# Software-pipelined evacuation in the first Strassen group of the FFN: deferred PSUM reads, look-ahead operand sums, and group 0 moved under manual scheduling

A Trainium2 kernel in Tile, reviewed for correctness before it was run.

## The reference

~~~python
import jax, jax.numpy as jnp
from jax import lax
import numpy as np
D_MODEL = 1024
BATCH = 1
SEQ = 1024
DEPTH = 1
N_ATT_HEADS = 8
ATT_HEAD_DIM = 64
ATT_WIDTH = N_ATT_HEADS * ATT_HEAD_DIM
KV_LATENT = 128
IDX_HEADS = 4
IDX_DIM = 64
TOPK_MAX = 256
Q_BLOCK = 128
N_MLP_GROUPS = 8
MLP_GROUP_DIM = 64
MLP_WIDTH = N_MLP_GROUPS * MLP_GROUP_DIM
CHUNK = 128
MIX_WIDTH = ATT_WIDTH + MLP_WIDTH
D_FF = 2816
DEEPNORM_ALPHA = float((2 * DEPTH) ** 0.25)
DEEPNORM_BETA = float((8 * DEPTH) ** -0.25)
LN_EPS = 1e-5
IN_COLS = ATT_WIDTH + KV_LATENT + IDX_HEADS * IDX_DIM + IDX_DIM + IDX_HEADS + 2 * MLP_WIDTH
SPLITS = tuple(np.cumsum([ATT_WIDTH, KV_LATENT, IDX_HEADS * IDX_DIM, IDX_DIM, IDX_HEADS]).tolist())
kernel_name = "hybrid_dsa_gmlp_macaron_deepnorm"
def _layernorm(x, g, b):
    xf = x.astype(jnp.float32)
    mu = jnp.mean(xf, axis=-1, keepdims=True)
    var = jnp.mean(jnp.square(xf - mu), axis=-1, keepdims=True)
    y = (xf - mu) * lax.rsqrt(var + LN_EPS)
    return (y * g.astype(jnp.float32) + b.astype(jnp.float32)).astype(x.dtype)
def _rmsnorm(x, g):
    xf = x.astype(jnp.float32)
    y = xf * lax.rsqrt(jnp.mean(jnp.square(xf), axis=-1, keepdims=True) + LN_EPS)
    return (y * g.astype(jnp.float32)).astype(x.dtype)
def _swiglu(x, w1, w3, w2):
    return (jax.nn.silu(x @ w1) * (x @ w3)) @ w2
def _sparse_attention(q, c, qi, ki, wi, w_uk, w_uv, topk):
    B, L = q.shape[0], q.shape[1]
    q_abs = jnp.einsum('blhd,hcd->blhc', q, w_uk) * (ATT_HEAD_DIM ** -0.5)
    wi_s = wi.astype(jnp.float32) * (IDX_HEADS ** -0.5)
    ki_f = ki.astype(jnp.float32)
    key_pos = jnp.arange(L)
    def block(i):
        start = i * Q_BLOCK
        qa = lax.dynamic_slice_in_dim(q_abs, start, Q_BLOCK, axis=1)
        qib = lax.dynamic_slice_in_dim(qi, start, Q_BLOCK, axis=1)
        wib = lax.dynamic_slice_in_dim(wi_s, start, Q_BLOCK, axis=1)
        t = start + jnp.arange(Q_BLOCK)
        causal = key_pos[None, :] <= t[:, None]
        logit = jnp.einsum('bqhd,bsd->bqhs', qib.astype(jnp.float32), ki_f) * (IDX_DIM ** -0.5)
        score = jnp.einsum('bqh,bqhs->bqs', wib, jax.nn.relu(logit))
        score = jnp.where(causal[None], score, -jnp.inf)
        _, sel = lax.top_k(score, topk)
        c_sel = jax.vmap(lambda cb, ib: cb[ib])(c, sel)
        valid = sel <= t[None, :, None]
        sc = jnp.einsum('bqhc,bqkc->bqhk', qa.astype(jnp.float32), c_sel.astype(jnp.float32))
        sc = jnp.where(valid[:, :, None, :], sc, -jnp.inf)
        p = jax.nn.softmax(sc, axis=-1).astype(c.dtype)
        o_lat = jnp.einsum('bqhk,bqkc->bqhc', p, c_sel)
        return jnp.einsum('bqhc,hcd->bqhd', o_lat, w_uv)
    out = lax.map(block, jnp.arange(L // Q_BLOCK))
    return out.transpose(1, 0, 2, 3, 4).reshape(B, L, ATT_WIDTH)
def _chunked_gmlp(z, gln_g, gln_b, ws, bs):
    B, L = z.shape[0], z.shape[1]
    z = jax.nn.gelu(z)
    u, v = jnp.split(z, 2, axis=-1)
    v = _layernorm(v, gln_g, gln_b)
    v = v.reshape(B, L // CHUNK, CHUNK, N_MLP_GROUPS, MLP_GROUP_DIM)
    tri = jnp.tril(jnp.ones((CHUNK, CHUNK), dtype=bool))
    ws_c = jnp.where(tri[None], ws, jnp.zeros_like(ws))
    sv = jnp.einsum('gts,bnsgd->bntgd', ws_c, v) + bs.T[None, None, :, :, None]
    return u * sv.reshape(B, L, MLP_WIDTH)
def _mixer(h, w_in, kv_norm_g, w_uk, w_uv, gln_g, gln_b, ws, bs, w_out, topk):
    B, L, _ = h.shape
    proj = h @ w_in
    q, c, qi, ki, wi, z = jnp.split(proj, SPLITS, axis=-1)
    q = q.reshape(B, L, N_ATT_HEADS, ATT_HEAD_DIM)
    c = _rmsnorm(c, kv_norm_g)
    qi = qi.reshape(B, L, IDX_HEADS, IDX_DIM)
    att = _sparse_attention(q, c, qi, ki, wi, w_uk, w_uv, topk)
    gm = _chunked_gmlp(z, gln_g, gln_b, ws, bs)
    return jnp.concatenate([att, gm], axis=-1) @ w_out
def setup_inputs(seed: int = 0) -> dict:
    key = jax.random.key(seed)
    ks = jax.random.split(key, 24)
    f32 = jnp.float32
    def nrm(k, shape, scale):
        return jax.random.normal(k, shape, f32) * scale
    def gain(k, shape):
        return 1.0 + 0.01 * jax.random.normal(k, shape, f32)
    L_ = DEPTH
    return {
        "x": jax.random.normal(ks[0], (BATCH, SEQ, D_MODEL), f32),
        "ffn1_w1": nrm(ks[1], (L_, D_MODEL, D_FF), D_MODEL ** -0.5),
        "ffn1_w3": nrm(ks[2], (L_, D_MODEL, D_FF), D_MODEL ** -0.5),
        "ffn1_w2": nrm(ks[3], (L_, D_FF, D_MODEL), DEEPNORM_BETA * D_FF ** -0.5),
        "ln1_g": gain(ks[4], (L_, D_MODEL)),
        "ln1_b": nrm(ks[5], (L_, D_MODEL), 0.01),
        "w_in": nrm(ks[6], (L_, D_MODEL, IN_COLS), D_MODEL ** -0.5),
        "kv_norm_g": gain(ks[7], (L_, KV_LATENT)),
        "w_uk": nrm(ks[8], (L_, N_ATT_HEADS, KV_LATENT, ATT_HEAD_DIM), KV_LATENT ** -0.5),
        "w_uv": nrm(ks[9], (L_, N_ATT_HEADS, KV_LATENT, ATT_HEAD_DIM), DEEPNORM_BETA * KV_LATENT ** -0.5),
        "gmlp_ln_g": gain(ks[10], (L_, MLP_WIDTH)),
        "gmlp_ln_b": nrm(ks[11], (L_, MLP_WIDTH), 0.01),
        "gmlp_ws": nrm(ks[12], (L_, N_MLP_GROUPS, CHUNK, CHUNK), 0.5 * CHUNK ** -0.5),
        "gmlp_bs": gain(ks[13], (L_, N_MLP_GROUPS, CHUNK)),
        "w_out": nrm(ks[14], (L_, MIX_WIDTH, D_MODEL), DEEPNORM_BETA * MIX_WIDTH ** -0.5),
        "ln2_g": gain(ks[15], (L_, D_MODEL)),
        "ln2_b": nrm(ks[16], (L_, D_MODEL), 0.01),
        "ffn2_w1": nrm(ks[17], (L_, D_MODEL, D_FF), D_MODEL ** -0.5),
        "ffn2_w3": nrm(ks[18], (L_, D_MODEL, D_FF), D_MODEL ** -0.5),
        "ffn2_w2": nrm(ks[19], (L_, D_FF, D_MODEL), DEEPNORM_BETA * D_FF ** -0.5),
        "ln3_g": gain(ks[20], (L_, D_MODEL)),
        "ln3_b": nrm(ks[21], (L_, D_MODEL), 0.01),
    }
def reference(x, ffn1_w1, ffn1_w3, ffn1_w2, ln1_g, ln1_b, w_in, kv_norm_g, w_uk, w_uv,
              gmlp_ln_g, gmlp_ln_b, gmlp_ws, gmlp_bs, w_out, ln2_g, ln2_b,
              ffn2_w1, ffn2_w3, ffn2_w2, ln3_g, ln3_b):
    L = x.shape[1]
    topk = min(TOPK_MAX, L // 4)
    for l in range(DEPTH):
        x = _layernorm(DEEPNORM_ALPHA * x + 0.5 * _swiglu(x, ffn1_w1[l], ffn1_w3[l], ffn1_w2[l]),
                       ln1_g[l], ln1_b[l])
        m = _mixer(x, w_in[l], kv_norm_g[l], w_uk[l], w_uv[l], gmlp_ln_g[l], gmlp_ln_b[l],
                   gmlp_ws[l], gmlp_bs[l], w_out[l], topk)
        x = _layernorm(DEEPNORM_ALPHA * x + m, ln2_g[l], ln2_b[l])
        x = _layernorm(DEEPNORM_ALPHA * x + 0.5 * _swiglu(x, ffn2_w1[l], ffn2_w3[l], ffn2_w2[l]),
                       ln3_g[l], ln3_b[l])
    return x
_first_inputs = setup_inputs
def setup_inputs(seed=0):
    import zlib
    import numpy as np
    out = dict(_first_inputs(seed))
    spreads = {}
    factors = {'ln1_g': 5.562,
     'ln1_b': 5.116,
     'kv_norm_g': 47.356,
     'gmlp_ln_g': 64.0,
     'gmlp_ln_b': 64.0,
     'gmlp_bs': 44.023,
     'ln2_g': 26.398,
     'ln2_b': 25.997,
     'ln3_g': 35.149,
     'ln3_b': 32.42}
    for name, (base, spread) in spreads.items():
        noise = np.random.default_rng([zlib.crc32(name.encode()), seed]).standard_normal(out[name].shape)
        drawn = base * np.exp(spread * noise) if base else spread * noise
        out[name] = __import__('jax').numpy.asarray(drawn.astype(out[name].dtype))
    for name, factor in factors.items():
        out[name] = (out[name] * factor).astype(out[name].dtype)
    return out
_narrow_inputs = setup_inputs
def setup_inputs(seed=0):
    out = dict(_narrow_inputs(seed))
    wider = {'gmlp_ln_g': 9.99,
     'gmlp_ln_b': 10.02,
     'gmlp_bs': 5.24,
     'ln2_g': 4.62,
     'ln2_b': 4.68,
     'ln3_g': 6.66,
     'ln3_b': 6.7}
    for name, times in wider.items():
        mean = out[name].mean()
        out[name] = (mean + times * (out[name] - mean)).astype(out[name].dtype)
    return out
_drawn_inputs = setup_inputs
def setup_inputs(seed=0):
    import zlib
    import numpy as np
    out = dict(_drawn_inputs(seed))
    spreads = {}
    factors = {}
    for name, (base, spread) in spreads.items():
        noise = np.random.default_rng([zlib.crc32(name.encode()), seed]).standard_normal(out[name].shape)
        drawn = base * np.exp(spread * noise) if base else spread * noise
        out[name] = __import__('jax').numpy.asarray(drawn.astype(out[name].dtype))
    for name, factor in factors.items():
        out[name] = (out[name] * factor).astype(out[name].dtype)
    return out
~~~

## The kernel before

This version passed the check below.

Parts that the change does not touch are left out, as marked.

~~~python
from contextlib import ExitStack
import concourse.bass as bass
import concourse.tile as tile
from concourse import mybir
from concourse.masks import make_identity
F32 = mybir.dt.float32
F32R = mybir.dt.float32r
I32 = mybir.dt.int32
BF16 = mybir.dt.bfloat16
I8 = mybir.dt.int8
AF = mybir.ActivationFunctionType
ALU = mybir.AluOpType
AX = mybir.AxisListType
PAR = {'NP': 21, 'NW': 2, 'NB': 15, 'P0': 3, 'B': [0, 0, 0, 0, 0, 0, 0, 2], 'C': [0, 1, 0, 0, 0, 0, 1, 0], 'Q': [6, 0, 0, 1], 'W': [1, 4, 1, 3, 3, 4, 0, 0], 'A': [3, 0, 4, 3, 2, 3, 0, 5, 2, 0, 3, 1, 0, 1, 0, 2], 'L': 3, 'PN': [1, 1, 1, 1], 'E': 4, 'O': [0, 1, 2, 3], 'AQ': 4, 'D4': 2, 'M7': 2, 'NK': [2, 4, 6, 8], 'AK': 5, 'TP': 0, 'CUT': [384, 0, 512, 256], 'LS': 12, 'LX': 5, 'LP': 5, 'LE': [0, 0, 1, 1, 1, 0, 1], 'SE': 0, 'TE': 1, 'HE': 0, 'W2S': 0, 'W2L': 0, 'HL': 0, 'CV': 1, 'WO': 11, 'S6': 1, 'WJ': 8, 'HJ': 8, 'EO': 1, 'EN': 1, 'PX': [1, 2, 2], 'SI': 1, 'FG': 6, 'XR': [0, 2, 0, 0, 0, 1, 0, 1], 'QA': [0, 0, 0, 1, 0, 0, 0, 1, 0, 1, 0, 0, 0, 0, 0, 0], 'HT': 3, 'KO': [7, 5, 4, 6], 'K1': [1, 1], 'K1B': [4], 'K2': [2], 'K2B': [], 'S1': 1, 'LG': [1, 1, 0, 0, 1, 0, 1, 1, 1, 1, 0, 1, 1, 1], 'XV': [0, 1, 1, 0, 0, 0, 1]}
P = 128
T = 1024
D = 1024
KD = D // P
NT = T // P
HALF = 512
DFF = 2816
NF = DFF // P
NH = 8
EPS = 1e-5
BIG = float(2 ** 100)
ALPHA = float(2 ** 0.25)
N_PAGES = PAR["NP"]
N_W = PAR["NW"]
N_BIG = PAR["NB"]
EARLY = 4
class Net:
    def __init__(self, ctx, nc, tc, ins, out):
        self.nc, self.tc, self.ins, self.out = nc, tc, ins, out
        pool = lambda name, **kw: ctx.enter_context(tc.tile_pool(name=name, **kw))
# ... lines 35 to 40 left out
        self.ident = self.const.tile([P, P], F32, tag="ident", name="ident")
        make_identity(nc, self.ident)
        self.mhalf = self.const.tile([P, NT], F32, tag="mhalf", name="mhalf")
        nc.gpsimd.memset(self.mhalf, -0.5)
    def large(self, s, shape, dt=F32R):
        return self.work.tile(list(shape), dt, tag="big", bufs=N_BIG, name=self.name(s))
# ... lines 47 to 49 left out
    def page(self, s, shape=(P, 1024), dt=F32):
        return self.work.tile(list(shape), dt, tag="page", bufs=N_PAGES, name=self.name(s))
# ... lines 52 to 54 left out
    def raw(self, s, shape=(P, 1024)):
        return self.work.tile(list(shape), F32, tag="w", bufs=N_W, name=self.name(s))
    def small(self, s, w):
        return self.work.tile([P, w], F32, tag=f"s{w}", bufs=16 if w == 1 else 6, name=self.name(s))
    def marks(self, engine, n):
        return self.work.tile([P, 1024], I8, tag=engine, bufs=1, name=self.name(engine))[:, :n]
    def bank(self, s):
        return self.psum.tile([P, HALF], F32, tag="one", bufs=4, name=self.name(s))
    def banks(self, s):
        return self.psum.tile([P, 2 * HALF], F32, tag="two", bufs=2, name=self.name(s))
    def split(self, src, hi, lo, eng=None):
        nc = self.nc
        nc.scalar.activation(hi, src, AF.Copy)
        (eng or nc.vector).tensor_tensor(lo, src, hi.bitcast(F32), ALU.subtract)
    def split_far(self, ps, hi, lo):
        nc = self.nc
# ... lines 71 to 73 left out
        nc.scalar.activation(hi, t, AF.Copy)
        nc.gpsimd.tensor_tensor(lo, t, hi.bitcast(F32), ALU.subtract)
    def load_w(self, src, s, shape=(P, 1024), eng=None, page=False):
        raw = self.raw(s, shape)
        self.nc.sync.dma_start(raw, src)
        if page:
            hi, lo = self.page(s + "h", shape, F32R), self.page(s + "l", shape, F32R)
        else:
            hi, lo = self.both(s, shape)
        self.split(raw, hi, lo, eng)
# ... lines 84 to 106 left out
    def layernorm(self, dst, src, g, b, cut=0):
# ... lines 108 to 115 left out
        self.rsqrt(rs, mv[:, 1:2], EPS)
        if cut:
            nm = self.small("nm", 1)
            V.scalar_tensor_tensor(nm, mv[:, 0:1], -1.0, rs, ALU.mult, ALU.mult)
            s = slice(0, cut)
            nc.scalar.activation(dst[:, s], src[:, s], AF.Identity, bias=nm, scale=rs)
            nc.gpsimd.tensor_tensor(dst[:, s], dst[:, s], g[:, s], ALU.mult)
            nc.gpsimd.tensor_tensor(dst[:, s], dst[:, s], b[:, s], ALU.add)
        s = slice(cut, n)
        V.scalar_tensor_tensor(dst[:, s], src[:, s], mv[:, 0:1], g[:, s], ALU.subtract, ALU.mult)
        V.scalar_tensor_tensor(dst[:, s], dst[:, s], rs, b[:, s], ALU.mult, ALU.add)
    def rows(self, name):
        src = self.ins[name]
        n = src.shape[-1]
        t = self.page(name, (P, n))
        self.nc.sync.dma_start(t, src.partition_broadcast(P))
        return t
    def to_act(self, t, src):
        if t % 4 == 0:
            self.new_act(t // 4)
        two = self.banks("tr") if t < 4 else None
        for q in range(2):
            ps = self.bank("tr") if t >= 4 else two[:, q * HALF : (q + 1) * HALF]
            for j in range(4):
                k = 4 * q + j
                self.nc.tensor.transpose(ps[:, j * P : (j + 1) * P], src[:, k * P : (k + 1) * P], self.ident)
            ps = ps.rearrange("p (k c) -> p k c", k=4)
            self.split(ps, *(y[:, t % 4] for y in self.act[t // 4, q]))
    def engine(self, n):
        return [self.nc.vector, self.nc.gpsimd][n]
    def parts(self, src, eng):
        hi, lo = (self.page(n, tuple(src.shape), F32R) for n in ("hi", "lo"))
        self.split(src, hi, lo, eng)
        return hi, lo
    def in_order(self, n=2):
        if n == 0:
            return ExitStack()
        return self.tc.manual_schedule(engines={mybir.EngineType.Activation, mybir.EngineType.DVE} if n == 2 else {mybir.EngineType.DVE})
    def x_block(self, n):
        if n not in self.x_blocks:
            self.x_blocks[n] = self.large("x", (P, 4, HALF), F32)
        return self.x_blocks[n]
    X_BLOCK = {1: 0, 2: 1, 3: 2, 5: 3, 6: 4, 7: 5, 4: 4}
    def x_sums(self, m, k):
        V = self.nc.vector
        block = lambda n: self.x_block(n)[:, k]
        if m == 6:
            V.tensor_tensor(block(3), block(5), block(0), ALU.subtract)
            V.tensor_tensor(block(4), block(2), block(3), ALU.subtract)
        if m == 7:
            V.tensor_tensor(block(5), block(2), block(5), ALU.subtract)
        if m == 4:
            V.tensor_tensor(block(4), block(1), block(4), ALU.subtract)
    def ffn(self, name, w13, w2, begin, meanwhile, load_acc, norm, after):
        nc, V = self.nc, self.nc.vector
        E = self.engine
        NG = NF // 2
        hid = self.dram.tile([NG, P, 7, HALF], F32, tag=name, name=name)
        spill = self.dram.tile([EARLY, P, 2, HALF], F32, tag=name + "_c1", name=name + "_c1")
        plan = [(g + e, m) for g in range(0, EARLY, 2) for m in (1, 2) for e in range(2)]
        plan += [(0, m) for m in (6, 5, 7, 3, 4)] + [(g, m) for g in range(1, EARLY) for m in (6, 7, 5, 4, 3)]
        plan += [(g, m) for g in range(EARLY, NG) for m in (1, 6, 2, 7, 5, 4, 3)]
        xplan = [(m, k) for m in (1, 2, 6, 5, 7, 3, 4) for k in range(4)]
        blocks, first_blocks, lefts, xs, sums, due = {}, {}, {}, {}, {}, []
        def left(n):
            for g, m in plan[len(lefts) : n]:
                if g < EARLY and m in (1, 2):
                    lefts[g, m] = self.parts(first_blocks[g, m], V)
                    continue
                a = blocks[g]
                if m == 6:
                    a[5] = self.page("S", (P, 2, HALF))
                    V.tensor_tensor(a[5], a[7], a[4], ALU.add)
                    a[6] = a[1]
                    V.tensor_tensor(a[7], a[1], a[7], ALU.subtract)
                    V.tensor_tensor(a[6], a[5], a[1], ALU.subtract)
                if m == (5 if g else 3):
                    V.tensor_tensor(a[2], a[2], a[6], ALU.subtract)
                    a[3] = a[2]
                lefts[g, m] = self.parts(a[m], E(PAR["LE"][m - 1] if g else 0))
        def halves(j):
            if j == 0:
                lefts[0, 1] = tuple(self.page(n, (P, 2, HALF), F32R) for n in ("hi", "lo"))
            self.split(first_blocks[0, 1][:, j], *(x[:, j] for x in lefts[0, 1]))
        def right(n):
            for m, k in xplan[len(xs) : n]:
                self.x_sums(m, k)
                if k % 2 == 0:
                    self.xp = self.large("xs", (P, 2, 2, HALF))
                xs[m, k] = self.xp[:, k % 2, 0], self.xp[:, k % 2, 1]
                self.split(self.x_block(self.X_BLOCK[m])[:, k], *xs[m, k])
        def product(g, m, ps, start=True):
            now = plan.index((g, m))
            for k in range(4):
                if now >= 2:
                    right(8 + 9 * (4 * (now - 2) + k + 1) // 16)
                left(now + (3 if now < 2 * EARLY else 1 + (k + PAR["LS"]) // 4))
                if k == 1:
                    for f in due:
                        f()
                    due.clear()
                w, x = lefts[g, m], xs[m, k]
                for j in range(2):
                    ks = slice(k * P, (k + 1) * P)
                    self.mm3(ps[:, j], (w[0][:, j, ks], w[1][:, j, ks]), x, start and k == 0, k == 3, m in (1, 2, 3, 5))
        def load(g, m, s=slice(0, 2), of=None):
            if of is None:
                a = blocks.setdefault(g, {}).setdefault(m, self.page("w13", (P, 2, HALF)))
            else:
                a = first_blocks.get((g, m))
                if a is None:
                    a = first_blocks[g, m] = self.page("w13", (P, 2, HALF))
            f, b = {1: (0, 0), 2: (0, 1), 7: (1, 0), 4: (1, 1)}[m]
            nc.sync.dma_start(a[:, s], w13[2 * g + f, b, :, s])
        pair = lambda: self.banks("ab").rearrange("p (j c) -> p j c", j=2)
        page = lambda s: self.page(s, (P, 2, HALF))
        def gated(t, c):
            nc.scalar.activation(t, c[:, 0], AF.Silu)
            V.tensor_tensor(t, t, c[:, 1], ALU.mult)
        def first(g, a):
            product(g, 1, a)
            c1 = page("c1")
            nc.scalar.activation(c1, a, AF.Copy)
            return c1
        def first_early(g, a):
            product(g, 1, a)
            c1 = sums[g] = page("c1")
            def keep():
                nc.scalar.activation(c1, a, AF.Copy)
                if g:
                    nc.scalar.dma_start(spill[g], c1)
            due.append(keep)
        def group(g, begun=None):
            if begun:
                h11 = begun
            else:
                a = pair()
                sums[g], h1 = first(g, a), page("h1")
                h11 = h1[:, 0]
            b = pair()
            product(g, 6, b)
            u2 = page("u2") if not begun or g == 0 else sums[g]
            V.tensor_tensor(u2, b, sums[g], ALU.add)
            if not begun:
                product(g, 2, a, start=False)
                gated(h11, a)
            h2 = page("h2")
            if g < NG - 1:
                if g + 1 < EARLY:
                    sums[g + 1] = page("u2")
                    nc.sync.dma_start(sums[g + 1], spill[g + 1])
                for m in (1, 2, 7, 4):
                    load(g + 1, m)
            u3, c = page("u3"), page("c22")
            if g == 0:
                a = pair()
                product(g, 5, a)
                V.tensor_tensor(c, a, u2, ALU.add)
                b = pair()
                product(g, 7, b)
                product(g, 3, a, start=False)
                V.tensor_tensor(c, b, c, ALU.add)
                gated(h2[:, 1], c)
                V.tensor_tensor(u3, b, u2, ALU.add)
            else:
                b = pair()
                product(g, 7, b)
                V.tensor_tensor(u3, b, u2, ALU.add)
                a = pair()
                product(g, 5, a)
                V.tensor_tensor(c, a, u3, ALU.add)
                gated(h2[:, 1], c)
            b = pair()
            product(g, 4, b)
            V.tensor_tensor(u3, b, u3, ALU.add)
            h12, s4 = (u3[:, 0], u3[:, 1]) if begun else (h1[:, 1], u3[:, 0])
            gated(h12, u3)
            if g:
                product(g, 3, a, start=False)
            V.tensor_tensor(u2, a, u2, ALU.add)
            gated(h2[:, 0], u2)
            e = E(PAR["HE"])
            s = c
            e.tensor_tensor(s[:, 0], h2[:, 0], h2[:, 1], ALU.add)
            e.tensor_tensor(s[:, 1], s[:, 0], h11, ALU.subtract)
            e.tensor_tensor(h2[:, 0], h11, h2[:, 0], ALU.subtract)
            e.tensor_tensor(s4, s[:, 1], h12, ALU.subtract)
            if begun:
                nc.sync.dma_start(hid[g, :, 0], h11)
                nc.sync.dma_start(hid[g, :, 1], h12)
            else:
                nc.sync.dma_start(hid[g, :, 0:2], h1)
            for i, t in enumerate((h2, s), 1):
                nc.sync.dma_start(hid[g, :, 2 * i : 2 * i + 2], t)
            nc.sync.dma_start(hid[g, :, 6], s4)
        load(0, 1, slice(0, 1), first_blocks)
        begin(0)
        load(0, 1, slice(1, 2), first_blocks)
        begin(1)
        load(1, 1, of=first_blocks)
        load(0, 2, of=first_blocks)
        begin(2)
        load(1, 2, of=first_blocks)
        begin(3)
        for g in range(2, EARLY, 2):
            for m in (1, 2):
                for e in range(2):
                    load(g + e, m, of=first_blocks)
        begun = []
        with self.in_order():
            halves(0)
            right(1)
            halves(1)
            right(4)
            left(3)
            right(8)
            for g in range(0, EARLY, 2):
                if g == EARLY - 2:
                    for m in (7, 4, 1, 2):
                        load(0, m)
                two = [pair() for _ in range(2)]
                hh = self.raw("hh", (P, 2, HALF))
                for e in range(2):
                    first_early(g + e, two[e])
                    if g == 0:
                        meanwhile(e)
                for e in range(2):
                    product(g + e, 2, two[e], start=False)
                    due.append(lambda e=e, two=two, hh=hh: gated(hh[:, e], two[e]))
                    begun.append(hh[:, e])
        for g in range(NG):
            group(g, *begun[g : g + 1])
        self.x_blocks = {}
        W = {}
        def load2(k):
            W[k] = self.large("w2", (P, 2, 2, HALF), F32)
            nc.sync.dma_start(W[k], w2[2 * k : 2 * k + 2].rearrange("f p (h c) -> p f h c", h=2))
        for k in range(NG):
            load2(k)
        def each(e, a, b, op):
            for x, y in zip(a, b):
                e.tensor_tensor(x, x, y, op)
        order2 = (1, 2, 6, 5, 3, 7, 4)
        plan2 = [(m, k) for m in order2[:5] for k in range(NG)]
        for k in range(NG + PAR["D4"]):
            if k < NG:
                plan2 += [(7, k), (40, k)]
            if k >= PAR["D4"]:
                plan2.append((4, k - PAR["D4"]))
        HID = {1: 0, 2: 1, 7: 2, 4: 3, 5: 4, 6: 5, 3: 6}
        raws, pieces, last = {}, {}, {}
        def weights(m, k):
            w = W[k]
            b11, b12, b21, b22 = w[:, 0, 0], w[:, 0, 1], w[:, 1, 0], w[:, 1, 1]
            e = E(PAR["W2S"])
            if m == 2:
                e.tensor_tensor(b11, b12, b11, ALU.subtract)
            if m == PAR["M7"]:
                e.tensor_tensor(b12, b22, b12, ALU.subtract)
            if m == 6:
                src = self.page("t2", (P, HALF))
                e.tensor_tensor(src, b22, b11, ALU.subtract)
                e.tensor_tensor(b21, src, b21, ALU.subtract)
                return src
            return {1: b11, 2: b21, 5: b11, 3: b22, 7: b12, 40: b21}[m]
        def prepare(n):
            for m, k in plan2[len(pieces) : n]:
                b = None
                slots = [W[k][:, i // 2, i % 2] for i in range(4)]
                if m == 40:
                    nc.sync.dma_start(slots[0], hid[k, :, HID[4]])
                    last[k] = self.large("last", (P, 4, HALF))
                    self.split(weights(m, k), last[k][:, 2], last[k][:, 3], E(PAR["W2L"]))
                    pieces[m, k] = None
                    continue
                if m == 4:
                    hi, lo, bh, bl = (last[k][:, i] for i in range(4))
                    self.split(slots[0], hi, lo, E(PAR["HL"]))
                    pieces[m, k] = (hi, lo), (bh, bl)
                    continue
                if k % 2 == 0:
                    two = min(2, NG - k)
                    r = self.raw("hid", (P, two, HALF))
                    nc.sync.dma_start(r, hid[k : k + two, :, HID[m]].rearrange("k p c -> p k c"))
                    raws[m] = r
                a = self.page("a", (P, 2, HALF), F32R)
                self.split(raws[m][:, k % 2], a[:, 0], a[:, 1], E(PAR["HL"]))
                b = self.page("b", (P, 2, HALF), F32R)
                self.split(weights(m, k), b[:, 0], b[:, 1], E(PAR["W2L"]))
                pieces[m, k] = (a[:, 0], a[:, 1]), (b[:, 0], b[:, 1])
        def tile2(m, k, j, ps):
            a, b = pieces[m, k]
            tl = slice(j * P, (j + 1) * P)
            self.mm3(ps[j], (a[0][:, tl], a[1][:, tl]), b, m in (1, 6, 5, 3) and k == 0, k == NG - 1, m != 6)
        def add2(dst, ps, f=0.5):
            V.scalar_tensor_tensor(dst, ps, f, dst, ALU.mult, ALU.add)
        for m in order2[:6]:
            if m in (1, 5):
                X = [self.bank("y") for _ in range(4)]
            if m in (6, 3):
                Y = [b[:, s] for b in (self.banks("z") for _ in range(2)) for s in (slice(0, HALF), slice(HALF, D))]
            ps = X if m in (1, 2, 5) else Y
            for k in range(NG):
                prepare(plan2.index((m, k)) + 1 + PAR["LP"])
                for j in range(4):
                    tile2(m, k, j, ps)
                if m == 1 and k == PAR["AQ"]:
                    acc = load_acc()
                    C11, C12 = ([acc[j][:, s] for j in range(4)] for s in (slice(0, HALF), slice(HALF, D)))
                    C21, C22 = ([acc[4 + j][:, s] for j in range(4)] for s in (slice(0, HALF), slice(HALF, D)))
                    each(E(PAR["CV"]), C21, C22, ALU.subtract)
                    each(E(PAR["CV"]), C22, C12, ALU.subtract)
                if m == 7 and k in PAR["NK"]:
                    t = PAR["NK"].index(k)
                    norm(t, acc[t])
            for j in range(4):
                add2({2: C11, 7: C22}.get(m, C12)[j], ps[j], -0.5 if m == 3 else 0.5)
            if m == 3:
                each(E(PAR["CV"]), C22, C12, ALU.add)
        each(E(PAR["CV"]), C21, C22, ALU.add)
        for j in range(4):
            for k in range(NG):
                prepare(plan2.index((4, k)) + 1 + PAR["LP"])
                tile2(4, k, j, X)
# ... lines 440 to 442 left out
            norm(4 + j, acc[4 + j])
        return [lambda t=t: after(t, acc[t]) for t in range(4, NT)]
    def load_x(self, n):
        src = self.ins["xT"].rearrange("(b k p) (h c) -> b h p k c", b=2, k=4, h=2)
# ... lines 447 to 451 left out
        }[n]:
            self.nc.sync.dma_start(self.x_block(i)[:, k], src[b, h, :, k])
    def to_x(self, t, src):
        h, cols = t // 4, slice((t % 4) * P, (t % 4) * P + P)
# ... lines 456 to 461 left out
    def load_acc(self, src):
        acc = []
        for t in range(NT):
            a = self.page("xacc")
            self.nc.sync.dma_start(a, src[t * P : (t + 1) * P, :])
            self.nc.scalar.activation(a, a, AF.Copy, scale=ALPHA)
            acc.append(a)
        return acc
    def mixer_consts(self):
        nc, ins = self.nc, self.ins
        c = self.const
        self.kvg = c.tile([P, P], F32, tag="kvg", name="kvg")
        nc.sync.dma_start(self.kvg, ins["kv_norm_g"].partition_broadcast(P))
        self.bs = c.tile([P, NH], F32, tag="bs", name="bs")
        nc.sync.dma_start(self.bs, ins["bsT"])
        self.wi = c.tile([P, NT, 4], F32, tag="wi", name="wi")
    def gate_consts(self):
        nc, ins = self.nc, self.ins
        raw = self.raw("ws", (P, NH, P))
        nc.sync.dma_start(raw, ins["wsT"])
        nc.gpsimd.affine_select(
            out=raw, in_=raw, pattern=[[0, NH], [1, P]], compare_op=ALU.is_ge, fill=0.0, base=0, channel_multiplier=-1
# ... lines 484 to 486 left out
        self.glg = self.page("glg", (P, 2, HALF))
        nc.sync.dma_start(self.glg[:, 0], ins["gmlp_ln_g"].partition_broadcast(P))
        nc.sync.dma_start(self.glg[:, 1], ins["gmlp_ln_b"].partition_broadcast(P))
    def w_uk(self):
        nc, ins = self.nc, self.ins
        raw = self.raw("wuk", (P, NH, P))
        nc.sync.dma_start(raw, ins["w_ukT"])
        nc.scalar.activation(raw, raw, AF.Copy, scale=0.125)
        self.wuk = self.both("wuk", (P, NH, P))
        self.split(raw, *self.wuk)
    def w_uv(self):
        nc = self.nc
        raw = self.raw("wuv", (P, 4, 2, 64))
        nc.sync.dma_start(raw, self.ins["w_uvT"])
        hi, lo = self.both("wuv", (P, 4, 2, P))
        nc.gpsimd.memset(hi.bitcast(F32), 0.0)
# ... lines 503 to 523 left out
    def stack(self, dst, ps, lo, s):
        nc = self.nc
        nc.scalar.activation(dst[0][:, s], ps, AF.Copy)
        nc.scalar.activation(dst[1][64:128, s], ps[64:128], AF.Copy)
        nc.vector.tensor_tensor(lo[:, s], ps, dst[0][:, s].bitcast(F32), ALU.subtract)
        for j in range(2):
            nc.gpsimd.dma_start(dst[j][64 - 64 * j : 128 - 64 * j, s], lo[64 * j : 64 * j + 64, s])
    def mm2(self, out, a, b, flip=False):
        for n, x in enumerate(b):
            l, r = (x, a) if flip else (a, x)
            self.nc.tensor.matmul(out, l, r, start=n == 0, stop=n == 1)
    def indexer_operands(self, tail, piece, early):
# ... lines 536 to 538 left out
        def project(i, w, t0, n):
            ps = self.proj_t(w, t0, n)
            s = slice(t0 * P, (t0 + n) * P)
            if i == 6:
                self.split(ps, self.ki[0][:, s], self.ki[1][:, s])
            else:
                self.stack(self.qi[2 * i - 8 : 2 * i - 6], ps, lo[i - 4], s)
        wk, w0 = self.load_t(6, PAR["TP"] > 0), self.load_t(4, PAR["TP"] > 1)
# ... lines 547 to 551 left out
        EO = PAR["EO"]
        if EO == 1:
            project(5, w1, 2, 2)
            early()
        for n, f in enumerate(tail):
            f()
            if EO == 2 and n == PAR["EN"]:
# ... lines 559 to 568 left out
        if EO == 0:
            early()
        for t, _ in enumerate(piece, 4):
            self.pump(PAR["P0"])
            if PAR["SI"]:
# ... lines 574 to 595 left out
    def chunks(s):
        return (1, max(s, 256)) if s <= HALF else (2, s // 2)
    def scores(self, i):
        nc = self.nc
# ... lines 600 to 603 left out
        for h in range(4):
# ... lines 605 to 612 left out
            if h == 0:
                nc.vector.tensor_scalar(dst, rl, wi, None, ALU.mult)
            else:
                nc.vector.scalar_tensor_tensor(dst, rl, wi, dst, ALU.mult, ALU.add)
        nc.gpsimd.affine_select(
            out=dst[:, i * P :], in_=dst[:, i * P :], pattern=[[-1, P]], compare_op=ALU.is_ge, fill=-3.0e38, base=0, channel_multiplier=1
        )
    def topk(self, blocks, plan):
        nc, V = self.nc, self.nc.vector
        w = len(blocks)
        n_act = max(plan(b) for b in range(32))
        lo = min(plan(b) for b in range(32))
        tag = f"tk{blocks[0]}"
        val, fa, fb, d, m, fn, need, *limits = (self.const.tile([P, w], F32, tag=f"{tag}{n}", name=f"{tag}{n}") for n in range(8 + n_act - lo))
        di, mi, fni = d.bitcast(I32), m.bitcast(I32), fn.bitcast(I32)
        for n, thr in zip(range(lo, n_act + 1), limits):
            for j, i in enumerate(blocks):
                nc.gpsimd.memset(thr[:, j : j + 1], float((i + 1) * P - (512 if j < n else 256)))
        def below(f, j):
            s = self.score[blocks[j]]
            V.tensor_scalar(self.marks("dve", s.shape[-1]), s, f, None, ALU.is_lt, ALU.add, accum_out=val[:, j : j + 1])
        def count(f, n):
            for j, i in enumerate(blocks):
                fj = 0.0 if f is None else f[:, j : j + 1]
                if j < n:
                    s = self.score[i]
                    out = self.marks("act", s.shape[-1])
                    nc.scalar.activation(out, s, AF.Sign, bias=fj, scale=-1.0, accum_out=val[:, j : j + 1])
                else:
                    below(fj, j)
            V.tensor_tensor(di, val, limits[n - lo], ALU.is_gt)
        count(None, plan(31))
        V.tensor_scalar(mi, di, -1.0, None, ALU.mult)
        V.tensor_scalar(fa.bitcast(I32), mi, 1 << 30, None, ALU.bitwise_xor)
        yield
        for b in range(30, -1, -1):
            V.tensor_scalar(fni, fa.bitcast(I32), (1 << b) >> 1, None, ALU.bitwise_xor)
            count(fa, plan(b))
            V.scalar_tensor_tensor(fb.bitcast(I32), di, b, fni, ALU.logical_shift_left, ALU.bitwise_xor)
            fa, fb = fb, fa
            yield
        if n_act:
# ... lines 655 to 660 left out
            if lo < n_act:
                V.tensor_scalar(val[:, :lo], val[:, :lo], -256.0, None, ALU.add)
                V.tensor_tensor(di[:, c], val[:, c], limits[0][:, c], ALU.is_le)
            else:
                V.tensor_scalar(val[:, c], val[:, c], -256.0, None, ALU.add)
                V.tensor_tensor(di[:, c], val[:, c], limits[0][:, c], ALU.is_le)
# ... lines 667 to 673 left out
        for i in sorted(blocks):
# ... lines 675 to 678 left out
            if PAR["FG"]:
                nc.scalar.activation(self.marks("act", n), s, AF.Sign, bias=t, scale=-1.0, accum_out=val[:, j : j + 1])
                V.tensor_scalar(val[:, j : j + 1], val[:, j : j + 1], -BIG / 2, BIG / 2 * (n - 512), ALU.mult, ALU.add)
            else:
                V.tensor_scalar(self.marks("dve", n), s, t, 256.0, ALU.is_gt, ALU.subtract, accum_out=need[:, j : j + 1])
                V.tensor_scalar(need[:, j : j + 1], need[:, j : j + 1], -BIG, None, ALU.mult)
            nc.gpsimd.tensor_scalar(self.bias[i], s, t, -BIG, ALU.is_lt, ALU.mult)
# ... lines 686 to 689 left out
            yield
            V.tensor_tensor_scan(rank, eq, eq, 0.0, ALU.add, ALU.min)
            if PAR["FG"]:
                V.scalar_tensor_tensor(need[:, j : j + 1], rank[:, n - 1 : n], 0.5, val[:, j : j + 1], ALU.mult, ALU.add)
# ... lines 694 to 714 left out
    def gate(self, vn):
        nc = self.nc
        for q in range(2):
            sv = self.page("sv", (P, 4, 256))
            for gg in range(4):
# ... lines 720 to 725 left out
                )
            self.sv.append(sv)
    def gated(self, t, ps, u0):
        nc = self.nc
        V = nc.gpsimd
# ... lines 731 to 738 left out
    def to_gmT(self, t, gm):
        nc = self.nc
        if t % 2 == 0:
            self.gmT.append((self.page("gmh", (P, 2, 4, P), F32R), self.page("gml", (P, 2, 4, P), F32R)))
        hi, lo = self.gmT[-1]
        pt = self.bank("tr")
# ... lines 745 to 749 left out
    def wout(self, wo, lhs, x, scale, far=0):
# ... lines 751 to 754 left out
        for mh in range(2):
# ... lines 756 to 759 left out
            if far:
                nc.scalar.activation(y[:, ms], ps, AF.Copy)
            else:
                nc.vector.scalar_tensor_tensor(x[:, ms], x[:, ms], scale, ps, ALU.mult, ALU.add)
        if far:
# ... lines 765 to 772 left out
    def q_abs(self, q):
        self.w_uk()
        for h in range(2):
            for head in range(NH):
                ps = self.bank("qa")
                self.mm2(ps, q[head][:, h * HALF : (h + 1) * HALF], [x[:, head] for x in self.wuk], True)
                if PAR["QA"][8 * h + head]:
                    self.split_far(ps, *self.act_cols(4 * h, 4, head))
                else:
                    self.split(ps.rearrange("p (t c) -> p t c", t=4), *self.act_cols(4 * h, 4, head))
    def softmax(self, i, head):
# ... lines 784 to 796 left out
        bv = self.bias[i].rearrange("p (j c) -> p j c", j=n)
        V.tensor_tensor_reduce(pv, view, bv, -1.0, 3.0e38, ALU.add, ALU.min, m)
        p = p[:, :s]
        nc.scalar.activation(p, p, AF.Exp, bias=m, scale=-1.0, accum_out=l)
# ... lines 801 to 803 left out
    def attend(self, i, hg, ps4, olat, pending):
        nc = self.nc
        o = self.bank("ol")
        for j in range(i + 1):
# ... lines 808 to 812 left out
            self.mm3(o, (self.c[0][:, j], self.c[1][:, j]), (pT[:, 0], pT[:, 1]), j == 0, j == i)
            if j == min(i, PAR["HJ"]) and pending:
                pending.pop(0)()
        o = o.rearrange("p (h c) -> p h c", h=4)
        self.split(o, olat[0][:, :, i % 2], olat[1][:, :, i % 2])
    def attention(self, x1, norm, after):
# ... lines 819 to 837 left out
        def finish(t):
            x = self.page("xr")
            nc.sync.dma_start(x, x1[t * P : (t + 1) * P, :])
            at, b = attT[t // 2], t % 2
            self.wout(wo, lambda k: (at[0][:, k, b], at[1][:, k, b]), x, 1.0)
            norm(t, x)
            later.append(lambda: after(t, x))
            if t >= 2:
                later.pop(0)()
        def complete(job):
            values(job)
            if job[2]:
                pending.append(lambda: heads(*job[:2]))
        prev, pending, wo = None, [], None
        for n, job in enumerate([(pair, hg, b) for pair in PAR["O"] for hg in range(2) for b in range(2)]):
            pair, hg, b = job
            while 2 * pair + b not in self.masked:
                self.pump(1)
            ready[job] = []
            for hh in range(4):
                ready[job].append(self.softmax(2 * pair + b, 4 * hg + hh))
            self.pump(PAR["A"][4 * pair + 2 * hg + b])
            if prev:
# ... lines 861 to 873 left out
    def mixer(self, x1, tail, norm, after):
# ... lines 875 to 886 left out
        b0 = self.const.tile([P, 896], BF16, tag="bias", name="bias")
# ... lines 888 to 894 left out
        def early():
            self.scores(2)
            self.scores(3)
            self.bg[:] = [self.topk([3, 2], lambda b: PAR["K1"][sum(b < x for x in PAR["K1B"])])]
        self.bg = []
        self.indexer_operands(tail, first(), early)
        if not PAR["SI"]:
            for i in (4, 5, 6, 7):
                self.scores(i)
        self.bg.append(self.topk(PAR["KO"], lambda b: PAR["K2"][sum(b < x for x in PAR["K2B"])]))
        u0 = self.page("u0", (P, NT, P))
        self.gate_consts()
# ... lines 907 to 915 left out
        for t, ps in self.piece(ins["w_inC"]):
            if t == 0:
                vn = self.gate_norm(1)
            gm.append(self.gated(t, ps, u0))
            if t:
                self.to_gmT(t - 1, gm[t - 1])
# ... lines 922 to 930 left out
        for t in range(NT):
            x = self.page("xr")
            nc.sync.dma_start(x, x1[t * P : (t + 1) * P, :])
            hi, lo = self.gmT[t // 2]
            self.wout(wo, lambda k: (hi[:, t % 2, k], lo[:, t % 2, k]), x, ALPHA, PAR["XR"][t])
            nc.sync.dma_start(x1[t * P : (t + 1) * P, :], x)
            self.pump(PAR["W"][t])
        for j in range(2, 4):
# ... lines 939 to 947 left out
    def run(self):
        nc, ins = self.nc, self.ins
        x1 = self.dram.tile([T, D], F32, tag="x1", name="x1_spill")
        x2 = self.dram.tile([T, D], F32, tag="x2", name="x2_spill")
        gb = {}
        def normed(n, dst):
            def norm(t, x):
                if n not in gb:
                    gb[n] = self.rows(f"ln{n}_g"), self.rows(f"ln{n}_b")
                last = n == 3 and t == NT - 1
                cut = PAR["CUT"][3] if last else PAR["CUT"][n - 1]
                self.layernorm(x, x, *gb[n], cut)
                for s in (slice(0, cut), slice(cut, D)) if last else (slice(0, D),):
                    nc.sync.dma_start(dst[t * P : (t + 1) * P, s], x[:, s])
            return norm
        nothing = lambda n: None
        tail = self.ffn("f1", ins["ffn1_w13"], ins["ffn1_w2"], self.load_x, nothing, lambda: self.load_acc(ins["x"]), normed(1, x1), self.to_act)
        tail = self.mixer(x1, tail, normed(2, x2), self.to_x)
        def rest(n):
            tail[n]()
        self.ffn("f2", ins["ffn2_w13"], ins["ffn2_w2"], nothing, rest, lambda: self.load_acc(x2), normed(3, self.out[0]), lambda t, x: None)
def layouts(i):
    import numpy as np
# ... lines 971 to 980 left out
    w = i["w_in"][0]
    cols = lambda lo, n: w[:, lo : lo + n]
    q, lat, qi, ki, wi, u, v = (cols(o, n) for o, n in ((0, 512), (512, 128), (640, 256), (896, 64), (960, 4), (964, 512), (1476, 512)))
    wt = np.concatenate([q, qi, ki, ki], 1)
# ... lines 985 to 996 left out
def program(nc, shapes):
    ins = {n: nc.dram_tensor(f"in_{n}_dram", s, F32, kind="ExternalInput").ap() for n, s in shapes.items()}
    out = nc.dram_tensor("out_0_dram", (1, T, D), F32, kind="ExternalOutput").ap()
# ... lines 1000 to 1011 left out
~~~

## The change

The change extends the in-order ACT/DVE region of each feed-forward layer to cover the products of group 0, so that its PSUM reads no longer hold up operand splitting. Evacuations of group 0 go onto the `due` list and run at step k == 1 of the following product, and left operands are prepared after those evacuations. The right-operand sums in `x_sums` are issued one step ahead of the split that uses them. This keeps DVE ahead of ACT and frees x blocks before the last `xs` tile needs a slot. The begin(3) load also moves behind two more weight loads, and the x split cadence starts one product later.

~~~diff
--- before.py
+++ after.py
@@ -197,24 +197,27 @@
             if j == 0:
                 lefts[0, 1] = tuple(self.page(n, (P, 2, HALF), F32R) for n in ("hi", "lo"))
             self.split(first_blocks[0, 1][:, j], *(x[:, j] for x in lefts[0, 1]))
         def right(n):
-            for m, k in xplan[len(xs) : n]:
-                self.x_sums(m, k)
+            for i in range(len(xs), min(n, len(xplan))):
+                m, k = xplan[i]
+                for q in xplan[(i + 1 if i else 0) : i + 2]:
+                    self.x_sums(*q)
                 if k % 2 == 0:
                     self.xp = self.large("xs", (P, 2, 2, HALF))
                 xs[m, k] = self.xp[:, k % 2, 0], self.xp[:, k % 2, 1]
                 self.split(self.x_block(self.X_BLOCK[m])[:, k], *xs[m, k])
         def product(g, m, ps, start=True):
             now = plan.index((g, m))
             for k in range(4):
-                if now >= 2:
-                    right(8 + 9 * (4 * (now - 2) + k + 1) // 16)
-                left(now + (3 if now < 2 * EARLY else 1 + (k + PAR["LS"]) // 4))
+                if now >= 3:
+                    right(8 + 9 * (4 * (now - 3) + k + 1) // 16)
                 if k == 1:
                     for f in due:
                         f()
                     due.clear()
+                if k or now > 2 * EARLY + 4:
+                    left(now + (3 if now < 2 * EARLY else 1 + (k + PAR["LS"]) // 4))
                 w, x = lefts[g, m], xs[m, k]
                 for j in range(2):
                     ks = slice(k * P, (k + 1) * P)
                     self.mm3(ps[:, j], (w[0][:, j, ks], w[1][:, j, ks]), x, start and k == 0, k == 3, m in (1, 2, 3, 5))
@@ -245,8 +248,9 @@
                 if g:
                     nc.scalar.dma_start(spill[g], c1)
             due.append(keep)
         def group(g, begun=None):
+            then = due.append if g == 0 else lambda f: f()
             if begun:
                 h11 = begun
             else:
                 a = pair()
@@ -254,9 +258,9 @@
                 h11 = h1[:, 0]
             b = pair()
             product(g, 6, b)
             u2 = page("u2") if not begun or g == 0 else sums[g]
-            V.tensor_tensor(u2, b, sums[g], ALU.add)
+            then(lambda b=b: V.tensor_tensor(u2, b, sums[g], ALU.add))
             if not begun:
                 product(g, 2, a, start=False)
                 gated(h11, a)
             h2 = page("h2")
@@ -269,15 +273,21 @@
             u3, c = page("u3"), page("c22")
             if g == 0:
                 a = pair()
                 product(g, 5, a)
-                V.tensor_tensor(c, a, u2, ALU.add)
+                then(lambda: V.tensor_tensor(c, a, u2, ALU.add))
                 b = pair()
                 product(g, 7, b)
+                def out7(b=b):
+                    V.tensor_tensor(c, b, c, ALU.add)
+                    V.tensor_tensor(u3, b, u2, ALU.add)
+                    gated(h2[:, 1], c)
+                then(out7)
                 product(g, 3, a, start=False)
-                V.tensor_tensor(c, b, c, ALU.add)
-                gated(h2[:, 1], c)
-                V.tensor_tensor(u3, b, u2, ALU.add)
+                def out3():
+                    V.tensor_tensor(u2, a, u2, ALU.add)
+                    gated(h2[:, 0], u2)
+                then(out3)
             else:
                 b = pair()
                 product(g, 7, b)
                 V.tensor_tensor(u3, b, u2, ALU.add)
@@ -286,42 +296,45 @@
                 V.tensor_tensor(c, a, u3, ALU.add)
                 gated(h2[:, 1], c)
             b = pair()
             product(g, 4, b)
-            V.tensor_tensor(u3, b, u3, ALU.add)
             h12, s4 = (u3[:, 0], u3[:, 1]) if begun else (h1[:, 1], u3[:, 0])
-            gated(h12, u3)
+            def out4():
+                V.tensor_tensor(u3, b, u3, ALU.add)
+                gated(h12, u3)
+            then(out4)
             if g:
                 product(g, 3, a, start=False)
-            V.tensor_tensor(u2, a, u2, ALU.add)
-            gated(h2[:, 0], u2)
-            e = E(PAR["HE"])
-            s = c
-            e.tensor_tensor(s[:, 0], h2[:, 0], h2[:, 1], ALU.add)
-            e.tensor_tensor(s[:, 1], s[:, 0], h11, ALU.subtract)
-            e.tensor_tensor(h2[:, 0], h11, h2[:, 0], ALU.subtract)
-            e.tensor_tensor(s4, s[:, 1], h12, ALU.subtract)
-            if begun:
-                nc.sync.dma_start(hid[g, :, 0], h11)
-                nc.sync.dma_start(hid[g, :, 1], h12)
-            else:
-                nc.sync.dma_start(hid[g, :, 0:2], h1)
-            for i, t in enumerate((h2, s), 1):
-                nc.sync.dma_start(hid[g, :, 2 * i : 2 * i + 2], t)
-            nc.sync.dma_start(hid[g, :, 6], s4)
+                V.tensor_tensor(u2, a, u2, ALU.add)
+                gated(h2[:, 0], u2)
+            def out():
+                e = E(PAR["HE"])
+                s = c
+                e.tensor_tensor(s[:, 0], h2[:, 0], h2[:, 1], ALU.add)
+                e.tensor_tensor(s[:, 1], s[:, 0], h11, ALU.subtract)
+                e.tensor_tensor(h2[:, 0], h11, h2[:, 0], ALU.subtract)
+                e.tensor_tensor(s4, s[:, 1], h12, ALU.subtract)
+                if begun:
+                    nc.sync.dma_start(hid[g, :, 0], h11)
+                    nc.sync.dma_start(hid[g, :, 1], h12)
+                else:
+                    nc.sync.dma_start(hid[g, :, 0:2], h1)
+                for i, t in enumerate((h2, s), 1):
+                    nc.sync.dma_start(hid[g, :, 2 * i : 2 * i + 2], t)
+                nc.sync.dma_start(hid[g, :, 6], s4)
+            then(out)
         load(0, 1, slice(0, 1), first_blocks)
         begin(0)
         load(0, 1, slice(1, 2), first_blocks)
         begin(1)
         load(1, 1, of=first_blocks)
         load(0, 2, of=first_blocks)
         begin(2)
         load(1, 2, of=first_blocks)
-        begin(3)
-        for g in range(2, EARLY, 2):
-            for m in (1, 2):
-                for e in range(2):
-                    load(g + e, m, of=first_blocks)
+        for g, m in plan[4 : 2 * EARLY]:
+            if (g, m) == (2, 2):
+                begin(3)
+            load(g, m, of=first_blocks)
         begun = []
         with self.in_order():
             halves(0)
             right(1)
@@ -342,9 +355,10 @@
                 for e in range(2):
                     product(g + e, 2, two[e], start=False)
                     due.append(lambda e=e, two=two, hh=hh: gated(hh[:, e], two[e]))
                     begun.append(hh[:, e])
-        for g in range(NG):
+            group(0, begun[0])
+        for g in range(1, NG):
             group(g, *begun[g : g + 1])
         self.x_blocks = {}
         W = {}
         def load2(k):
~~~

## The check

The check is the build for the chip, then a run in the instruction-level simulator with its race detector on. The run must end, and the outputs must be finite and agree with the reference within bounds. The ways it can end:

A. it passes
B. a data race: two accesses to the same memory (SBUF, PSUM or DRAM) that nothing orders, a PSUM bank conflict among them
C. a semaphore race: a wait that different increments can meet, or an increment or clear that is not ordered with a wait and can change what the wait sees
D. deadlock or hang: instructions wait on each other for ever, whether the build finds the cycle, the simulator stops, or the run times out
E. NaN or inf turns up in an output or on the way
F. wrong values: finite, but they differ from the reference by more than the check allows
G. a read of memory that was never written or still holds another tile's data, or an access out of bounds
H. the build refuses the kernel: no space, an operand or instruction that the hardware rules do not allow, or a check of the builder such as low-precision accumulation
I. the chip stops the program with an error

## The review, before the run

**Least trusted: look-ahead in `right` against `meanwhile`.** `for q in xplan[(i + 1 if i else 0) : i + 2]: self.x_sums(*q)` issues the sums of step i + 1 before the split of step i. The prologue calls `right(8)`, so i reaches 7. There the slice is `xplan[8:9]`, which is (6, 0). `x_sums(6, 0)` computes `block(3) = block(5) - block(0)` and then `block(4) = block(2) - block(3)`, over all 512 columns of k = 0.

In f1 blocks 5, 0 and 2 are loaded by `begin(0)` to `begin(3)` before the prologue, so this is safe.

In f2 `begin` is `nothing`, and the blocks are filled by `to_x`. `finish(t)` appends `after(t, x)` and pops one only for `t >= 2`. After t = 7 two calls remain, `to_x(6)` and `to_x(7)`. `rest(n)` runs `tail[n]()` through `meanwhile(e)`, after `first_early(0)` and `first_early(1)`, which is later in the program than `right(8)`.

`to_x` uses `h, cols = t // 4, slice((t % 4) * P, ...)`. Tiles 6 and 7 therefore fill columns 256 to 511 of the h = 1 blocks. The Winograd sums (T1 = B12 - B11, T2 = B22 - T1) identify blocks 5 and 2 as those blocks.

So in f2 `x_sums(6, 0)` reads columns 256:512 of `block(5)[:, 0]` and `block(2)[:, 0]` before they are written. Tile follows program order and makes the later `to_x` writes wait for this read. Nothing makes the read wait for the data. The "big" slots were all used earlier, so the bytes still belong to a previous tile.

The old code issued (6, 0) only at `now >= 2`, after both `meanwhile` calls. The new `now >= 3` delays the splits, but the look-ahead escapes it through the prologue.

**Slots of "big" (15).** First-write order is unchanged, because blocks 3 and 4 still precede xs(6). At i = 22 there are 12 xs tiles plus blocks 1, 2 and 4, which is 15. At i = 24 there are 13 xs plus blocks 1 and 4, again 15. At i = 26 `x_sums(4, 3)` is issued first, block 1 is freed, and 14 xs plus block 4 make 15. The look-ahead is what prevents a slot cycle under in-order DVE.

**Slots of "page" (21).** After product 8 the live pages are c1, a4, eight left pages, `sums[1]`, four loads and then `u2`: 16. Around product 10 the count is about 16, and around product 13 about 17. No cycle was found.

**PSUM pairs (2).**
- b of product 8 follows `gated` of group 2.
- a of product 9 follows `gated` of group 3, at product 8, k == 1.
- b of product 10 follows the `u2` sum, at product 9, k == 1.
- b of product 12 follows `out7`, at product 11, k == 1.
- The partial read `c = a + u2` is emitted in product 10, before product 3 accumulates into `a`.
- Accumulating again with start=False relies on bits set by product 5 in the same banks. The Trainium skill's PSUM page says such a matmul adds where the bit is set.

**Left operands.** Skipping `left` at k = 0 for `now <= 12` is safe. The preceding product reaches at least index now + 1 in the early phase and now + 2 later. Index 8 is covered by `left(10)` in product 7.

**Right operands.** At now = 8, k = 0 the target is 19, and at now = 11, k = 3 it is 28. Every `xs` exists before its product.

**Closures.** `b=b` pins the pair where `b` is later rebound. `a` is not rebound for g = 0. `out4` and `out` run in product 13, k == 1, with group 0's own locals.

**Semaphores and operands.** Tile generates all the waits. Shapes and dtypes of the moved operations are unchanged.

Chances: A 6%, B 1%, C 1%, D 6%, E 3%, F 6%, G 75%, H 1%, I 1%.

Forecast: G.

## The result

The version read memory that it had not written, or went out of bounds.

~~~text
RuntimeError: Attempt to read data for sbuf tensor x_1698_9836 (id: 1335) accessed memory that's potentially conflicting with
  - p_1512_8898 (line 46, 
~~~

## The repair

A later version passed the same check. Against the failing version:

~~~diff
--- before.py
+++ after.py
@@ -170,19 +170,19 @@
         nc, V = self.nc, self.nc.vector
         E = self.engine
         NG = NF // 2
         hid = self.dram.tile([NG, P, 7, HALF], F32, tag=name, name=name)
         spill = self.dram.tile([EARLY, P, 2, HALF], F32, tag=name + "_c1", name=name + "_c1")
         plan = [(g + e, m) for g in range(0, EARLY, 2) for m in (1, 2) for e in range(2)]
         plan += [(0, m) for m in (6, 5, 7, 3, 4)] + [(g, m) for g in range(1, EARLY) for m in (6, 7, 5, 4, 3)]
         plan += [(g, m) for g in range(EARLY, NG) for m in (1, 6, 2, 7, 5, 4, 3)]
         xplan = [(m, k) for m in (1, 2, 6, 5, 7, 3, 4) for k in range(4)]
-        blocks, first_blocks, lefts, xs, sums, due = {}, {}, {}, {}, {}, []
+        blocks, first_blocks, lefts, xs, sums, due, summed = {}, {}, {}, {}, {}, [], []
         def left(n):
             for g, m in plan[len(lefts) : n]:
                 if g < EARLY and m in (1, 2):
                     lefts[g, m] = self.parts(first_blocks[g, m], V)
                     continue
                 a = blocks[g]
                 if m == 6:
                     a[5] = self.page("S", (P, 2, HALF))
                     V.tensor_tensor(a[5], a[7], a[4], ALU.add)
@@ -194,20 +194,21 @@
                     a[3] = a[2]
                 lefts[g, m] = self.parts(a[m], E(PAR["LE"][m - 1] if g else 0))
         def halves(j):
             if j == 0:
                 lefts[0, 1] = tuple(self.page(n, (P, 2, HALF), F32R) for n in ("hi", "lo"))
             self.split(first_blocks[0, 1][:, j], *(x[:, j] for x in lefts[0, 1]))
         def right(n):
             for i in range(len(xs), min(n, len(xplan))):
                 m, k = xplan[i]
-                for q in xplan[(i + 1 if i else 0) : i + 2]:
+                for q in xplan[len(summed) : i + 2 if n > 8 else i + 1]:
                     self.x_sums(*q)
+                    summed.append(q)
                 if k % 2 == 0:
                     self.xp = self.large("xs", (P, 2, 2, HALF))
                 xs[m, k] = self.xp[:, k % 2, 0], self.xp[:, k % 2, 1]
                 self.split(self.x_block(self.X_BLOCK[m])[:, k], *xs[m, k])
         def product(g, m, ps, start=True):
             now = plan.index((g, m))
             for k in range(4):
                 if now >= 3:
                     right(8 + 9 * (4 * (now - 3) + k + 1) // 16)
~~~

## Which parts matter

Each of these was run through the same check:

- only the part of the repair at lines 179 to 179 (from `blocks, first_blocks, lefts, xs, sums, due = {}, {}, {}, {}, {}, []`) of the failing version: read memory that it had not written, or went out of bounds, as before

## Why

**The fault.** The new loop in `right` issues sums one step ahead of the splits:

`for q in xplan[(i + 1 if i else 0) : i + 2]:` / `self.x_sums(*q)`

The prologue calls `right(1)`, `right(4)` and `right(8)`, so i reaches 7. At i = 7 the slice is `xplan[8:9]`, which is (6, 0). Earlier slices hold only m = 1 and m = 2, for which `x_sums` does nothing. The one sum pulled into the prologue is therefore `x_sums(6, 0)`. It reads `block(5)` and `block(0)` to form `block(3)`, and then `block(2)` and `block(3)` to form `block(4)`, each over all 512 columns at k = 0.

**Why this fails in the second feed-forward layer.** In f1, `begin` is `self.load_x`, and it is called for 0 to 3 before the prologue. In f2, `begin` is `nothing`, and the blocks are filled by `to_x`. `finish(t)` queues one `after` call per tile and pops one only `if t >= 2`, so two calls are left over. These run through `meanwhile(e)` for e = 0 and 1, after `first_early(0)` and `first_early(1)`. That is later in the code than `right(8)`.

`cols` in `to_x` places tiles 6 and 7 in columns 256 to 511 of the h = 1 blocks. The sum therefore reads columns that have no write yet. Tile orders accesses to the same memory as the code lists them, so the later writes wait for the read and the read does not wait for them.

**The message.** It reports a read of an `x` tile that conflicts with a `p` tile created at line 46. Line 46 is the return of `large`, so `p` is an earlier holder of a "big" slot. The printed code uses that name for a tile in `softmax`, whose creation is left out and which runs in the mixer, after f1 and before f2. This places the failing read in f2.

**The repair.** The slice becomes `xplan[len(summed) : i + 2 if n > 8 else i + 1]`. The prologue never passes n above 8, so it issues no sum beyond (2, 3).

In product now = 3, the call at k = 0 is `right(8)`, which does nothing because eight entries exist. At k = 1 it is `right(9)`, and i = 8 issues (6, 0) and (6, 1). Product 3 is (1, 2), after both `meanwhile` calls, so the read now follows the writes and Tile orders it. This cures the fault and does not merely quiet the checker. The look-ahead stays in force from then on.

`summed.append(q)` and the start at `len(summed)` are needed with the condition. With the old start of `i + 1`, step i = 8 would begin at entry 9, and (6, 0) would never be summed. That combination was not run.

Declaring `summed` alone was run and failed as before, as expected, since nothing then uses the list. The slice and the append without the declaration were not run; the name would be undefined.

The rest of the change is untouched by the repair and stands in the version that passes. That covers the deferred evacuations of group 0, `left` after `due`, the moved `begin(3)` and the start at `now >= 3`.

**Not settled.** The message is cut off. It does not name the instruction, the columns, or which of blocks 5 and 2 was read. Only the first line of the body of `to_x` is printed.

## On a chip

On a chip the sum would take leftover bytes of earlier tiles in place of the last two token tiles at k = 0, and f2 would come out wrong for those rows, most likely with no error. Token tiles 2 and 3 would be wrong too, because `block(4)` at the same columns also enters `u3`, and so `h12`, through products 6 and 4. This rests on the code, where nothing makes the read wait for the `to_x` writes; no run on a chip is shown.

## The review in hindsight

The review named the cause and chose the right letter. The deciding step was to work the slice at the prologue's last trip: "so i reaches 7. There the slice is `xplan[8:9]`, which is (6, 0)". It then asked who fills the blocks in each of the two calls of `ffn`, instead of stopping at f1, where the loads precede the prologue.

It counted the leftover calls from `finish` (two, for tiles 6 and 7), placed them after `right(8)` in code order, and derived columns 256 to 511. It also saw that the new threshold `now >= 3` gives no protection, because "the look-ahead escapes it through the prologue".

Its prediction that the bytes "still belong to a previous tile" matches the conflict with `p`. Its findings of safety on slots, banks and deferred closures agree with the repaired version, which keeps those parts and passes.

## What to carry to other kernels

When a change issues work one step ahead, evaluate the look-ahead index at the last trip of every caller, the prologue included, and check that the inputs of that extra step are already written there in code order. Do this for each call of a shared routine, since one caller may load its inputs first and another may fill them through a callback that runs later. Tile keeps the order the code gives to accesses of the same memory, so a read issued before its write is not held back for it.
